# A change to a kernel

A Trainium2 kernel in raw Bass. Each change is traced through the code before it is run; then its result is given, and at the end why.

## The inputs

From the reference program:

~~~python
D_MODEL = 1024
BATCH = 1
SEQ = 512
DEPTH = 1
RET_HEADS = 4
RET_DK = 64
RET_DV = 128
RET_CHUNK = 128
DSA_HEADS = 8
DSA_KV_HEADS = 2
DSA_HD = 64
IDX_HEADS = 8
IDX_HD = 64
TOPK_MAX = 256
Q_BLOCK = 128
N_EXPERTS = 32
TOP_K = 4
D_EXPERT = D_MODEL
SWIGLU_LIMIT = 7.0
SWIGLU_ALPHA = 1.702
MOE_BLOCK = 128
EPS = 1e-6
RET_W = RET_HEADS * RET_DV
DSA_W = DSA_HEADS * DSA_HD
MIX_W = RET_W + DSA_W
IN_SPLITS = (RET_HEADS * RET_DK,
             RET_HEADS * RET_DK,
             RET_W,
             RET_W,
             DSA_HEADS * DSA_HD,
             DSA_KV_HEADS * DSA_HD,
             DSA_KV_HEADS * DSA_HD,
             IDX_HEADS * IDX_HD,
             IDX_HD,
             IDX_HEADS)
IN_COLS = sum(IN_SPLITS)
kernel_name = 'hybrid_retention_dsa_moe_layer'
_drawn_inputs = setup_inputs
def setup_inputs(seed: int = 0) -> dict:
    key = jax.random.key(seed)
    ks = jax.random.split(key, 16)
    f32 = jnp.float32
    def nrm(k, shape, scale):
        return jax.random.normal(k, shape, f32) * scale
    return {
        'x': nrm(ks[0], (BATCH, SEQ, D_MODEL), 1.0),
        'c': nrm(ks[1], (BATCH, D_MODEL), 1.0),
        'ada_w': nrm(ks[2], (DEPTH, D_MODEL, 6 * D_MODEL), 0.5 * D_MODEL ** -0.5),
        'ada_b': nrm(ks[3], (DEPTH, 6 * D_MODEL), 0.02),
        'norm1_g': 1.0 + nrm(ks[4], (DEPTH, D_MODEL), 0.02),
        'w_in': nrm(ks[5], (DEPTH, D_MODEL, IN_COLS), D_MODEL ** -0.5),
        'mix_scale': 1.0 + nrm(ks[6], (DEPTH, MIX_W), 0.02),
        'w_o': nrm(ks[7], (DEPTH, MIX_W, D_MODEL), MIX_W ** -0.5),
        'norm2_g': 1.0 + nrm(ks[8], (DEPTH, D_MODEL), 0.02),
        'router_w': nrm(ks[9], (DEPTH, D_MODEL, N_EXPERTS), D_MODEL ** -0.5),
        'router_b': nrm(ks[10], (DEPTH, N_EXPERTS), 0.01),
        'w_gu': nrm(ks[11], (DEPTH, N_EXPERTS, D_MODEL, 2 * D_EXPERT), D_MODEL ** -0.5),
        'b_gu': nrm(ks[12], (DEPTH, N_EXPERTS, 2 * D_EXPERT), 0.01),
        'w_down': nrm(ks[13], (DEPTH, N_EXPERTS, D_EXPERT, D_MODEL), D_EXPERT ** -0.5),
        'b_down': nrm(ks[14], (DEPTH, N_EXPERTS, D_MODEL), 0.01),
        'final_g': 1.0 + nrm(ks[15], (D_MODEL,), 0.02),
    }
def setup_inputs(seed=0):
    import zlib
    import numpy as np
    out = dict(_drawn_inputs(seed))
    spreads = {}
    factors = {'norm1_g': 3.105,
     'mix_scale': 6.937,
     'norm2_g': 11.527,
     'router_b': 21.462,
     'b_gu': 43.538,
     'b_down': 180.167,
     'final_g': 22.802}
    for name, (base, spread) in spreads.items():
        noise = np.random.default_rng([zlib.crc32(name.encode()), seed]).standard_normal(out[name].shape)
        drawn = base * np.exp(spread * noise) if base else spread * noise
        out[name] = __import__('jax').numpy.asarray(drawn.astype(out[name].dtype))
    for name, factor in factors.items():
        out[name] = (out[name] * factor).astype(out[name].dtype)
    return out
~~~

## The kernel

This version passes the check below. Parts that the changes do not touch are left out, as marked.

~~~python
import math
from contextlib import ExitStack
import numpy as np
import concourse.bass as bass
from concourse import mybir
ALU = mybir.AluOpType
ACT = mybir.ActivationFunctionType
AX = mybir.AxisListType
F32 = mybir.dt.float32
F32R = mybir.dt.float32r
BF16 = mybir.dt.bfloat16
I32 = mybir.dt.int32
U32 = mybir.dt.uint32
P = 128
D = 1024
S = 512
T = S // P
# ... lines 18 to 23 left out
E = 32
K = 4
# ... lines 26 to 37 left out
SLOT = 2048
SLOTS = 6
RING = 12
# ... lines 41 to 43 left out
GU, DN = 8, 4
CHUNKS = GU + DN
PARTS = 4
HALF = SLOT // 2
AHEAD = 4
# ... lines 49 to 51 left out
A_IQ = A_IK + 1
# ... lines 53 to 67 left out
AFTER_MIX = ["o00", "o01", "o10", "o11", "o20", "l0", "o21", "l1", "c0", "o30", "l2", "c1", "o31", "c2", "l3", "c3"]
SMALL = [name for name in AFTER_MIX if name[0] != "o"]
D_ = {name: D_WO + n for n, name in enumerate(AFTER_MIX)}
W_HALVES = 24
KEY_COLS = HD + IH
def parts_through(h):
# ... lines 74 to 86 stand in the diff
LOAD_RANK = [ORDER[:p].count("H") if m == "H" else N_WIDE + ORDER[:p].count("L") for p, m in enumerate(ORDER)]
def wide(i):
    return i >= E or ORDER[i] == "H"
def chunk_wide(n):
    i, c = divmod(n + DN, CHUNKS)
    if n < GU:
# ... lines 93 to 107 left out
def build(nc, x, c, ada_w, ada_b, norm1_g, w_in, mix_scale, w_o, norm2_g, router_w, router_b,
# ... lines 109 to 112 left out
    w_gu, b_gu, w_down, b_down = w_gu[0], b_gu[0], w_down[0], b_down[0]
# ... lines 114 to 117 left out
    b_rows_dram = nc.dram_tensor("b_rows_parts", (4, E, 256), F32, kind="Internal").ap()
    gate_dram = nc.dram_tensor("gate_rows", (S * K, 1), F32, kind="Internal").ap()
    ctx = ExitStack()
    with ctx:
        def sb(name, shape, dt=F32):
            return ctx.enter_context(nc.sbuf_tensor(name, shape, dt))
        def sem(name):
            return ctx.enter_context(nc.semaphore(name))
        banks = ctx.enter_context(nc.psum_tensor("bank", [P, 4096], F32))
        bank = [banks[:, 512 * i:512 * i + 512] for i in range(8)]
        ring = sb("ring", [P, SLOTS * SLOT])
        xs = sb("xs", [P, T, D])
# ... lines 130 to 132 left out
        def view(at, *dims):
            n = int(np.prod(dims))
            assert at + n <= AREA, (at, dims)
            v = area[:, at:at + n]
            if len(dims) == 2:
                v = v.rearrange("p (a b) -> p a b", a=dims[0])
            if len(dims) == 3:
                v = v.rearrange("p (a b c) -> p a b c", a=dims[0], b=dims[1])
            return v
# ... lines 142 to 180 left out
        uc = view(11264, D)
        ys = view(12288, D)
        upper = view(15360, 512)
        last_upper = view(13824, 512)
# ... lines 185 to 187 left out
        beyond = view(15888, NARROW)
        sg = view(13312, D)
        act = view(17408, D)
        g2_row = view(9216, D)
# ... lines 192 to 198 stand in the diff
        dist = sb("dist", [P, S])
        future = sb("future", [P, S])
        iota_p = dist[:, 0:P]
        after = dist[:, P:2 * P]
# ... lines 203 to 253 left out
        with ExitStack() as first:
            h_lo = first.enter_context(nc.sbuf_tensor("h_lo", [P, KD, S], F32R))
            h_hi = first.enter_context(nc.sbuf_tensor("h_hi", [P, KD, S], F32R))
            beyond_h = -(-nc.sbuf_base // 32) * 32
        ring_more = sb("ring_more", [P, 2 * SLOT])
        b_raw = bias_parts[:, 0:512]
        b_part = bias_parts[:, 768:768 + 3 * 256].bitcast(BF16).rearrange("p (j n) -> p j n", j=3)
        with ExitStack() as second:
# ... lines 262 to 275 stand in the diff
        gate_rows = routes[:, 640:768]
        hotC = routes[:, 512:640].rearrange("p (n e) -> p n e", e=E)
        hot32 = routes[:, 1024:1152].rearrange("p (t e) -> p t e", e=E)
        gate, gate_last = future[:, 65:66], future[:, 67:68]
# ... lines 280 to 287 left out
        landed = [sem(f"landed{i}") for i in range(SLOTS)]
        raw_in = [sem(f"raw_in{i}") for i in range(RING)]
        hi_ready, lo_ready, chunk_used = sem("hi_ready"), sem("lo_ready"), sem("chunk_used")
        bias_used, upper_moved, order_consts = sem("bias_used"), sem("upper_moved"), sem("order_consts")
# ... lines 292 to 333 left out
        b_rows_stored, b_rows_in = sem("b_rows_stored"), sem("b_rows_in")
        one_hot_cleared = sem("one_hot_cleared")
        b_down_in, b_down_ready, gate_of_ready = sem("b_down_in"), sem("b_down_ready"), sem("gate_of_ready")
        rows_left, gate_t_full, gate_t_ready = sem("rows_left"), sem("gate_t_full"), sem("gate_t_ready")
        sum_full, rows_added = sem("sum_full"), sem("rows_added")
        xt_full, xt_taken, at_full = sem("xt_full"), sem("xt_taken"), sem("at_full")
        ahi_ready, alo_ready = sem("ahi_ready"), sem("alo_ready")
        up_ready, glu_ready, act_ready, y_ready = sem("up_ready"), sem("glu_ready"), sem("act_ready"), sem("y_ready")
# ... lines 342 to 361 left out
        def raw(s):
            return chunk_raw[s][:]
# ... lines 364 to 383 left out
        class Opening:
            def __init__(self, i):
                self.i, self.n0 = i, CHUNKS * i
            def at(self, c):
                return self.n0 + c
            def raw_slot(self, c):
                return c
            def landed(self, c):
                return raw_in[c], self.i * 16 + 16
        class Later:
            def __init__(self, i):
                self.i = i
            def at(self, c):
                return self.i * CHUNKS + (c - DN)
            def raw_slot(self, c):
                return (c - DN) % RING
            def landed(self, c):
                return raw_in[self.raw_slot(c)], self.i * 16 + (16 if c >= DN else 0)
        def rows_of(t):
            rows = ring[:, t * K * D:(t + 1) * K * D] if t < T - 1 else ring_more[:]
# ... lines 404 to 414 left out
        def _(sp):
# ... lines 416 to 420 left out
            for t in range(T):
                sp.dma_start(xs[:, t, :], x[t * P:(t + 1) * P, :]).then_inc(x_in[t], 16)
            def load(n, dst, src):
                sp.dma_start(dst, src).then_inc(landed[n % SLOTS], 16)
# ... lines 425 to 436 left out
            def w_in_load(i, n):
                if i == 0:
                    load(n, wcols(n, KEY_COLS), win[:, :, 2816:2888])
                elif i in (4, 5):
                    d = wcols(n)
                    for a in range(2):
                        for b in range(2):
# ... lines 444 to 446 left out
                            if (a, b) == (1, 1):
                                q.then_inc(landed[n % SLOTS], 16)
# ... lines 449 to 467 left out
            def gu_chunk(period, c, e):
                s = period.raw_slot(c)
                sp.dma_start(raw(s), w_gu[e, c * P:(c + 1) * P, :]).then_inc(raw_in[s], 16)
            def down_chunk(period, c, q, e):
                s = period.raw_slot(c)
                src = w_down[e, 2 * q * P:(2 * q + 2) * P, :].rearrange("(p k) n -> p k n", k=2)
                sp.dma_start(raw(s).rearrange("p (k n) -> p k n", k=2), src).then_inc(raw_in[s], 16)
            def raw_free(period, c):
                sp.wait_ge(chunk_used, period.at(c) - (RING - 1))
            def up_bias(i, e):
                if not isinstance(i, int) or i >= E:
                    sp.wait_ge(bias_used, i)
                elif i > 1:
                    sp.wait_ge(bias_used, i - 1)
                bias_g = bias_of(i)
                for g in range(4):
                    sp.dma_start(bias_g[32 * g:32 * g + 3, :],
                                 bias_g_dram[g, e, :, :]).then_inc(bias_landed(i)[0], 16)
# ... lines 486 to 518 left out
            def down_chunks(i, e_before):
                period = Later(i)
                for q in range(DN):
                    raw_free(period, GU + q)
                    down_chunk(period, GU + q, q, e_before)
            def closing(i, e_before):
                period = Later(i)
# ... lines 526 to 550 stand in the diff
                opening(E, e_first)
                with sp.Fori(E + 1, ITEMS) as i:
                    e = sp.value_load(over_i[0:1, bass.ds(i - E, 1)], min_val=0, max_val=E - 1)
                    e_before = sp.value_load(over_i[0:1, bass.ds(i - (E + 1), 1)], min_val=0, max_val=E - 1)
                    gate_up_chunks(i, e)
                    down_chunks(i, e_before)
# ... lines 557 to 566 stand in the diff
                sp.dma_start(xs[:, t, :], sum_dram[t * P:(t + 1) * P, :]).then_inc(y_in[t], 16)
            for n in range(2 * T):
                t, cols = n // 2, half_cols(n)
                sp.wait_ge(out_ready, n + 1)
                sp.dma_start(out[t * P:(t + 1) * P, cols], xs[:, t, cols]).then_inc(out_done, 16)
            sp.wait_ge(out_done, 16 * 2 * T)
        @block.gpsimd
        def _(pool):
# ... lines 575 to 654 left out
            for t in range(T):
# ... lines 656 to 658 left out
                pool.dma_start(sum_dram[t * P:(t + 1) * P, :],
                               xs[:, t, :]).then_inc(first_half_stored if t < 2 else sum_stored, 16)
# ... lines 661 to 670 left out
            for g in range(4):
                rows = slice(32 * g, 32 * g + 32)
# ... lines 673 to 675 left out
            pool.dma_start(b_rows_dram.rearrange("g e n -> (g e) n"), b_down_cols).then_inc(b_rows_stored, 16)
# ... lines 677 to 694 left out
            def add_rows(i, before, rows, early=False):
                if not early:
                    pool.wait_ge(y_ready, i + 1)
# ... lines 698 to 700 left out
                if early:
                    pool.wait_ge(y_ready, i + 1)
                pool.wait_ge(aidx_ready, 1)
                pool.indirect_dma_start(out=sum_dram,
                                        out_offset=bass.IndirectOffsetOnAxis(ap=aidx[:, 0:1], axis=0),
                                        in_=rows, in_offset=None, bounds_check=last_token, oob_is_err=False,
                                        compute_op=ALU.add).then_inc(scattered, 16)
# ... lines 708 to 723 left out
            def closing(i):
                store(i, slice(i - 1, i))
                pool.wait_ge(scattered, i * 16)
# ... lines 727 to 751 left out
        def _(a):
# ... lines 753 to 757 left out
            def copy(dst, src, scale=1.0):
                return nc.scalar.activation(dst, src, ACT.Copy, scale=scale)
# ... lines 760 to 803 left out
            copy(ikT[0:HD, :], abank(A_IK)[0:HD, :]).then_inc(key_copied, 1)
            copy(iwT, abank(A_IK)[HD:KEY_COLS, :]).then_inc(act_taken, 1)
# ... lines 806 to 834 left out
            def rows_out_of_bank(half):
                a.wait_ge(rest_used, KD * (half + 1))
                copy(mrow[:, half, :], bank[7][:]).then_inc(mrow_ready, 1)
# ... lines 838 to 861 left out
            for h in range(RH):
# ... lines 863 to 867 left out
                copy(ro[:, :, h, :], b[:].rearrange("p (t e) -> p t e", t=T)).then_inc(ro_taken, 1)
# ... lines 869 to 887 left out
            def normal(t):
# ... lines 889 to 893 left out
                copy(xn2[:, t, :], xs[:, t, :], ri[:, t:t + 1]).then_inc(xn2_ready, 1)
# ... lines 895 to 910 left out
            def hi(period, c):
                n = period.at(c)
                a.wait_ge(*period.landed(c))
                if not isinstance(n, int) or n >= MAIN_CHUNKS:
                    a.wait_ge(chunk_used, n - (PARTS - 1))
                elif splits_before(n) >= PARTS:
                    a.wait_ge(chunk_used, SPLIT_CHUNKS[splits_before(n) - PARTS] + 1)
                copy(e_hi[:, c % PARTS, :], raw(period.raw_slot(c))).then_inc(hi_ready, 1)
# ... lines 919 to 928 left out
            def x_parts(i):
                for half in range(2):
                    a.wait_ge(xt_full, i * 2 + (half + 1))
                    for q in range(4):
                        k = 4 * half + q
                        last = affine(xgT[:, k, :], bank[6 + half][:, q * P:(q + 1) * P], a2[:, k:k + 1],
                                      modB[:, k:k + 1])
                    last.then_inc(xt_taken, 1)
                    if isinstance(i, int) and not wide(i):
                        continue
                    a.wait_ge(xt_taken, i * 2 + (half + 1))
                    copy(x_hi[:, 4 * half:4 * half + 4, :], xgT[:, 4 * half:4 * half + 4, :]).then_inc(xhi_ready, 1)
            def act_parts(i):
                for half in range(2):
                    a.wait_ge(at_full, i * 2 + (half - 1))
                    if isinstance(i, int) and not wide(i - 1):
                        copy(actT[:, 2 * half:2 * half + 2, :],
                             bank[6 + half][:, 0:256].rearrange("p (k n) -> p k n", k=2)).then_inc(ahi_ready, 1)
                        continue
                    copy(act_hi[:, 4 * half:4 * half + 4, :],
                         bank[6 + half].rearrange("p (k n) -> p k n", k=4)).then_inc(ahi_ready, 1)
            def glu(i, full):
                a.wait_ge(chunk_used, full)
                w = 512 if isinstance(i, int) and not wide(i) else 1024
                nc.scalar.activation(sg[:, 0:w], banks[:, 0:w], ACT.Gelu_apprx_sigmoid).then_inc(glu_ready, 1)
            def upper_rows(i):
                if not wide(i - 1):
                    a.wait_ge(chunk_used, Later(i).at(CHUNKS))
                    copy(upper[0:NARROW, :], bank[4][NARROW:P, :]).then_inc(upper_moved, 1)
            def first_opening():
# ... lines 959 to 971 left out
                a.wait_ge(chunk_used, period.at(GU))
                copy(x_hi[:, 0:4, :], xgT[:, 0:4, :]).then_inc(xhi_ready, 1)
                glu(0, period.at(GU))
                copy(x_hi[:, 4:8, :], xgT[:, 4:8, :]).then_inc(xhi_ready, 1)
# ... lines 976 to 985 left out
            def steady(i):
                period, after = Later(i), Later(i + 1)
                act_parts(i)
                for c in range(PARTS, CHUNKS):
                    hi(period, c)
                glu(i, period.at(GU))
# ... lines 992 to 997 stand in the diff
                if wide(i):
                    for c in range(PARTS, GU):
                        hi(period, c)
                early = GU if not wide(i - 1) else CHUNKS if wide(i) else GU + 2
# ... lines 1002 to 1020 stand in the diff
            hi(Opening(0), 2)
            a.wait_ge(bias_stored, 16)
            hi(Opening(0), 3)
            x_parts(0)
            a.wait_ge(gate_diff, 1)
            nc.scalar.activation(gates[:], dgate[:], ACT.Exp).then_inc(gate_exp, 1)
# ... lines 1027 to 1039 stand in the diff
                    hi(Opening(E), c)
                opening(E)
                with a.Fori(E + 1, ITEMS) as i:
                    steady(i)
                closing(ITEMS)
            nc.scalar.activation(nmax[:, 0, 0:1], epsc[:], ACT.Sqrt)
            for t in range(T):
                a.wait_ge(rows_added, t + 1)
# ... lines 1048 to 1051 left out
        def _(pe):
# ... lines 1053 to 1062 left out
            def have(n):
                pe.wait_ge(landed[n % SLOTS], 16 * (n // SLOTS + 1))
            pe.wait_ge(consts_ready, 1)
            pe.wait_ge(small_in, 16 * 5)
            pe.transpose(abank(A_VEC)[:, 0:72], vec_in, ident[0:72, 0:72]).then_inc(act_full, 1)
# ... lines 1068 to 1114 left out
            def by_feature(j, h, width=P, steps=range(KD)):
# ... lines 1116 to 1125 left out
                rows = slice(P if A_IQ <= j < A_IQ + 4 else 0, S)
# ... lines 1127 to 1171 left out
            def by_token(o, h, t):
                pair, rows = slice(h % AHEAD, h % AHEAD + 2), slice(t * P, (t + 1) * P)
# ... lines 1174 to 1391 left out
            def table_turned():
                pe.wait_ge(table_in, 1)
                pe.transpose(bank[5][:, 0:P], tabT, ident[:]).then_inc(table_full, 1)
# ... lines 1395 to 1417 left out
            def x_turn(i, half):
                for q in range(4):
# ... lines 1420 to 1429 stand in the diff
                if isinstance(i, int) and not wide(i - 1):
                    turn_narrow(half)
                    return
                pairs = act.rearrange("p (q f k) -> p q k f", q=DN, k=2)
                for q in range(4):
                    mm = pe.transpose(bank[6 + half][:, q * P:(q + 1) * P], pairs[:, 2 * half + q // 2, q % 2, :],
                                      ident[:])
                mm.then_inc(at_full, 1)
            def gate_up(period):
# ... lines 1439 to 1448 left out
                for b in range(4):
                    rows = slice(32 * b, 32 * b + 3)
                    mm = pe.matmul(bank[b][:], ones_b[rows, :], bias_g[rows, :], start=True, stop=False)
                mm.then_inc(bias_used, 1)
                for c in range(GU):
# ... lines 1454 to 1464 left out
                    for b in range(4):
                        lo = chunk_lo[period.raw_slot(c)][:, b * 512:b * 512 + 512]
                        mm = pe.matmul(bank[b][:], x_hi[:, c, :], lo, start=False, stop=(c == GU - 1))
                    mm.then_inc(chunk_used, 1)
                    if i is 0:
                        beside_first(c)
                    if i is 1 and c == 0:
# ... lines 1472 to 1478 stand in the diff
                pe.wait_ge(up_ready, i)
                pe.wait_ge(glu_ready, i)
                bias_g = bias_of(i)
                for g in range(4):
                    rows, half = slice(32 * g, 32 * g + 3), slice(NARROW * (g % 2), NARROW * (g % 2) + NARROW)
                    mm = pe.matmul(bank[g // 2][half, :], ones_b[rows, 0:NARROW], bias_g[rows, :], start=True,
# ... lines 1485 to 1492 stand in the diff
                                       start=False, stop=(c == GU - 1))
                    mm.then_inc(chunk_used, 1)
            def down_narrow(period, c0, out, turned, between=None):
                i = period.i
                pe.wait_ge(y_ready, i)
                pe.wait_ge(ahi_ready, i * 2)
                for n in range(DN):
                    pe.wait_ge(*period.landed(c0 + n))
                    w = raw(period.raw_slot(c0 + n))
                    for k in range(2):
                        left = turned[:, 2 * (n % 2) + k, NARROW * (n // 2):NARROW * (n // 2) + NARROW]
                        for q in range(2):
                            mm = pe.matmul(out[NARROW * q:NARROW * q + NARROW, :], left,
                                           w[:, k * D + q * 512:k * D + q * 512 + 512],
                                           start=(n == 0 and k == 0), stop=(n == DN - 1 and k == 1))
                    mm.then_inc(chunk_used, 1)
                    if between is not None and n == 2:
                        between()
            def down(period, c0, between=None):
                i = period.i
                if isinstance(i, int) and not wide(i - 1):
                    down_narrow(period, c0, bank[4], actT, between)
                    return
                pe.wait_ge(y_ready, i)
                pe.wait_ge(alo_ready, wides_before(i) * 2)
                for n in range(DN):
                    c = c0 + n
                    pe.wait_ge(hi_ready, splits_before(period.at(c)) + 1)
                    for k in range(2):
                        kk = 2 * n + k
                        for q in range(2):
                            cols = slice(k * D + q * 512, k * D + q * 512 + 512)
                            hi = e_hi[:, c % PARTS, cols]
                            pe.matmul(bank[4 + q][:], act_hi[:, kk, :], hi, start=(kk == 0), stop=False)
                            pe.matmul(bank[4 + q][:], act_lo[:, kk, :], hi, start=False, stop=False)
                    pe.wait_ge(lo_ready, splits_before(period.at(c)) + 1)
                    for k in range(2):
                        kk = 2 * n + k
                        for q in range(2):
                            cols = slice(k * D + q * 512, k * D + q * 512 + 512)
                            lo = chunk_lo[period.raw_slot(c)][:, cols]
                            mm = pe.matmul(bank[4 + q][:], act_hi[:, kk, :], lo, start=False, stop=(kk == KD - 1))
                    mm.then_inc(chunk_used, 1)
                    if between is not None and n == 2:
# ... lines 1537 to 1543 stand in the diff
                    for _ in range(8):
                        pe.matmul(bank[5][:], zeros[:, 0:P], zeros[:], start=True, stop=True)
                    return
# ... lines 1547 to 1550 left out
            def turned_taken(i, half):
                if isinstance(i, int) and not wide(i - 1):
                    pe.wait_ge(ahi_ready, i * 2 + (half - 1))
                else:
                    pe.wait_ge(alo_ready, wides_before(i - 1) * 2 + (half + 1))
            def steady(i):
                period = Later(i)
                if i is not 1:
                    pe.wait_ge(act_ready, i)
                    act_turn(i, 0)
                    act_turn(i, 1)
                if isinstance(i, int) and not wide(i):
                    gate_up_narrow(period)
                else:
                    gate_up(period)
                pe.wait_ge(gathered, i * 16 + 16)
                for half in range(2):
# ... lines 1568 to 1585 stand in the diff
                act_turn(i, 1)
                down(Later(i), 0)
            for _ in range(14):
                pe.matmul(bank[0][:], zeros[:, 0:P], zeros[:], start=True, stop=True)
            opening(0)
            pe.wait_ge(tables_ready, 1)
            steady(1)
            for i in range(2, E - 1):
# ... lines 1594 to 1603 stand in the diff
                pe.wait_ge(y_ready, E + 1)
                opening(E)
                with pe.Fori(E + 1, ITEMS) as i:
# ... lines 1607 to 1632 stand in the diff
            steps = [0]
            def done(ins):
                steps[0] += 1
                ins.then_inc(dve_step, 1)
                v.wait_ge(dve_step, steps[0])
            tt, ts, stt = nc.vector.tensor_tensor, nc.vector.tensor_scalar, nc.vector.scalar_tensor_tensor
            v.wait_ge(csig_ready, 1)
            tt(sc_c[:], cs[:], csig[:], ALU.mult).then_inc(silu_ready, 1)
# ... lines 1641 to 1657 left out
            for k in range(KD):
                if k == 2:
                    w_lo_part(2)
                if k < H_DVE:
                    v.wait_ge(act_taken, A_HT + k + 1)
                    ts(h_whole[k], hbank(k)[:], a1[:, k:k + 1], modA[:, k:k + 1], ALU.mult,
                       ALU.add).then_inc(h_copied, 1)
# ... lines 1665 to 1667 left out
                tt(h_lo[:, k, :], h_whole[k], h_hi[:, k, :].bitcast(F32), ALU.subtract).then_inc(h_lo_ready, 1)
            for h in range(3, 10):
                w_lo_part(h)
            for n in range(3 * IH):
# ... lines 1672 to 1675 left out
                stt(out=o, in0=rel[:, n % 3, 0:w], scalar=iw[:, t, h:h + 1],
                    in1=future[:, S - w:S] if h == 0 else o, op0=ALU.mult, op1=ALU.add).then_inc(rel_added, 1)
# ... lines 1678 to 1682 left out
            def x_rest_half(i, half):
                v.wait_ge(xhi_ready, wides_before(i) * 2 + (half + 1))
                at = slice(4 * half, 4 * half + 4)
                tt(x_lo[:, at, :], xgT[:, at, :], x_hi[:, at, :].bitcast(F32), ALU.subtract).then_inc(xlo_ready, 1)
# ... lines 1687 to 1689 left out
            def act_rest(i):
                for half in range(2):
                    v.wait_ge(ahi_ready, i * 2 + (half - 1))
# ... lines 1693 to 1713 left out
            for t in range(T):
                v.wait_ge(rgsig_ready, t + 1)
                tt(rgs[:, t, :], dbank(D_RG + t)[:], rsig[:, t, :], ALU.mult).then_inc(dve_taken, 1)
            def gate_rows():
                v.wait_ge(g_bias_in, 64)
                v.wait_ge(mrow_ready, 3)
                for half in range(2):
                    at = slice(64 * half, 64 * half + 64)
                    tt(g_vals[at, :], mrow[at, half, :], g_vals[at, :], ALU.add).then_inc(g_ready, 1)
# ... lines 1723 to 1755 left out
            def residual(t, q):
# ... lines 1757 to 1759 left out
                tt(tmp, dbank(j)[:], g_row[:, q * 512:(q + 1) * 512], ALU.mult).then_inc(dve_taken, 1)
                v.wait_ge(dve_taken, j + 1)
                tt(o, o, tmp, ALU.add).then_inc(x2_ready, 1)
# ... lines 1763 to 1774 left out
            def mix_columns(t, first, b, taken):
                tt(hT[:, first:first + 4, t * P:(t + 1) * P], b.rearrange("p (k n) -> p k n", n=P),
                   vecT[:, 64 + first:68 + first].unsqueeze(2).broadcast_to((P, 4, P)), ALU.mult).then_inc(taken, 1)
# ... lines 1778 to 1816 left out
            def choose(t):
                j = D_[f"l{t}"]
                v.wait_ge(dve_full, j + 1)
                tt(lgt[:, t, :], dbank(j)[:, 0:E], rb[:], ALU.add).then_inc(dve_taken, 1)
# ... lines 1821 to 1827 left out
                nc.vector.tensor_reduce(hot32[:, t, :], o.rearrange("p k e -> p e k"), AX.X,
                                        ALU.add).then_inc(hot_ready, 1)
# ... lines 1830 to 1865 left out
            v.wait_ge(dve_full, D_["c0"] + 1)
# ... lines 1867 to 1883 left out
            tt(dgate[:], top8[:, :, 0:K], top8[:, :, 0:1].broadcast_to((P, T, K)), ALU.subtract).then_inc(gate_diff, 1)
# ... lines 1885 to 1928 left out
            tt(gates[:], gates[:], ri[:, 0:T].unsqueeze(2).broadcast_to((P, T, K)), ALU.mult).then_inc(gates_ready, 1)
# ... lines 1930 to 1938 left out
            def clip(i, full):
                v.wait_ge(chunk_used, full)
                w = 512 if isinstance(i, int) and not wide(i) else 1024
                ts(uc[:, 0:w], banks[:, w:2 * w], LIMIT + 1.0, 1.0 - LIMIT, ALU.min, ALU.max).then_inc(up_ready, 1)
            def swiglu(i):
                v.wait_ge(up_ready, i + 1)
                v.wait_ge(glu_ready, i + 1)
                w = 512 if isinstance(i, int) and not wide(i) else 1024
                stt(out=act[:, 0:w], in0=sg[:, 0:w], scalar=GLU_TOP, in1=uc[:, 0:w], op0=ALU.min,
                    op1=ALU.mult).then_inc(act_ready, 1)
            def narrow_rows(rows, sums, moved, scale, count):
                n = slice(0, NARROW)
                stt(out=rows[n, 0:512], in0=sums[n, :], scalar=scale[n, :], in1=g2_row[n, 0:512], op0=ALU.mult,
                    op1=ALU.mult)
                v.wait_ge(upper_moved, count)
                stt(out=rows[n, 512:1024], in0=moved[n, :], scalar=scale[n, :], in1=g2_row[n, 512:1024], op0=ALU.mult,
                    op1=ALU.mult).then_inc(y_ready, 1)
# ... lines 1956 to 1962 stand in the diff
                v.wait_ge(gate_in, i * 16)
                if i is not 1:
                    v.wait_ge(scattered, (i - 1) * 16)
                if isinstance(i, int) and not wide(i - 1):
                    narrow_rows(ys, bank[4], upper, gate, narrows_before(i))
                    return
                stt(out=ys, in0=banks[:, 2048:3072], scalar=gate, in1=g2_row, op0=ALU.mult,
                    op1=ALU.mult).then_inc(y_ready, 1)
# ... lines 1971 to 2001 left out
            def mixed(i):
# ... lines 2003 to 2013 left out
                clip(i, period.at(GU))
                if wide(i):
                    for c in held:
                        lo(period, c)
                swiglu(i)
# ... lines 2019 to 2025 stand in the diff
                rows_out(i, period.at(CHUNKS))
            def gate_sums():
                v.wait_ge(gates_ready, 1)
                done(tt(hot, hot, gates.rearrange("p t k -> p (t k)").unsqueeze(2).broadcast_to((P, T * K, E)),
# ... lines 2030 to 2034 left out
            def last_one_hot():
                done(nc.vector.tensor_copy(last_token_of[:, 4:5], tok_i[:, E - 1:E]))
                for t in range(T):
                    done(ts(last_token_of[:, t:t + 1], last_token_of[:, 4:5], -float(P * t), None, ALU.add))
                for t in range(T):
                    ts(one_hot[:, t, :], iota_p, last_token_of[:, t:t + 1], None, ALU.is_equal)
            def closing(i):
                act_rest(i)
# ... lines 2043 to 2053 stand in the diff
                x_rest(E)
                for c in range(PARTS):
# ... lines 2056 to 2060 left out
                nc.vector.memset(one_hot, 0.0).then_inc(one_hot_cleared, 1)
                v.wait_ge(one_hot_cleared, 1)
            def final(t):
                v.wait_ge(last_root, t + 1)
                done(nc.vector.reciprocal(ri[:, t:t + 1], rt[:, t:t + 1]))
                for n in (2 * t, 2 * t + 1):
                    o = xs[:, t, half_cols(n)]
                    stt(out=o, in0=o, scalar=ri[:, t:t + 1], in1=fg_row[:, half_cols(n)], op0=ALU.mult,
                        op1=ALU.mult).then_inc(out_ready, 1)
# ... lines 2070 to 2077 stand in the diff
                if t + 1 < T:
                    add_rows_of(t + 1)
                v.wait_ge(rows_added, t + 1)
# ... lines 2081 to 2099 left out
~~~

## The check

Each version is built for the chip and then run in the instruction-level simulator with its race detector on. The run must end, and the outputs must be finite and agree with the reference within bounds. A version can fail by a data race, a semaphore race, a deadlock, NaN or inf, wrong values, a read of memory that it has not written, or a refusal by the build. The simulator fills memory that was never written with NaN and refuses most reads of bytes that still belong to an earlier tile.

## Change 1, to the kernel above

~~~diff
--- before.py
+++ after.py
@@ -74,13 +74,13 @@
     return max(h, 1)
 PAIRS = [(q, 4 + (q ^ 1)) for q in range(4)]
 STEPS = 4 * T
-SUM_BANKS = [2, 4, 6, 0]
+SUM_BANKS = [(2, 3), (5, 7), (0, 1), (4, 6)]
 TURN_LAG, VALUE_LAG = 2, 3
 OUT_UNITS = [(t, n, two) for t in range(T) for n in range(4) for two in range(2)]
 BESIDE = [1 if 4 <= i < STEPS else 2 if i >= STEPS else 0 for i in range(STEPS + VALUE_LAG)]
 ORDER = "HH" + "LHLHLHHLHLHLHHLHLHLHHLHLHHLHLL"
 NARROW = 64
-assert len(ORDER) == E and ORDER[:2] == "HH" and ORDER[-1] == "L"
+assert len(ORDER) == E and ORDER[:2] == "HH" and ORDER[-2:] == "LL"
 N_WIDE = ORDER.count("H")
 N_NARROW = E - N_WIDE
 assert (N_WIDE - 1) * (CAP + 1) > S * K
@@ -192,7 +192,7 @@
         fg_row = view(10240, D)
         bias_pair = [view(at, 256).bitcast(BF16) for at in (14336, 15952)]
         b_down_cols = view(14592, 256)
-        one_hot, ys_last = view(17408, T, P), uc
+        ys_last = uc
         ones_b = view(15104, P // 2).bitcast(BF16)
         ident = sb("ident", [P, P])
         ones = sb("ones", [P, P])
@@ -262,14 +262,15 @@
             hT = second.enter_context(nc.sbuf_tensor("hT", [P, KD, S], F32))
             ro = hT[:, 0:4, :].rearrange("p t (h e) -> p t h e", h=RH)
         last_actT = nc.alloc_sbuf_tensor_at("last_actT", [P, 4, P], F32, offset=-(-nc.sbuf_base // 32) * 32)
+        one_hot = nc.alloc_sbuf_tensor_at("one_hot", [P, T, P], F32, offset=-(-nc.sbuf_base // 32) * 32)[:]
         x_hi = sb("x_hi", [P, KD, P], F32R)
+        b_rows = nc.alloc_sbuf_tensor_at("b_rows", [P, D], F32, offset=-(-nc.sbuf_base // 32) * 32)[:]
         x_lo = sb("x_lo", [P, KD, P], F32R)
         routes = sb("routes", [P, 1736])
         expert_at = sb("expert_at", [1, E], I32)
         tie, load_rank, keep_rows = [nc.alloc_sbuf_tensor_at(name, [P, E], F32, offset=beyond_h + 4 * E * n)[:]
                                      for n, name in enumerate(("tie", "load_rank", "keep_rows"))]
         gate_t = routes[:, 0:128]
-        b_rows = ring[:, 4 * SLOT:4 * SLOT + D]
         last_token_of = routes[:, 768:773]
         hot = routes[:, 0:512].rearrange("p (n e) -> p n e", e=E)
         gate_of = routes[:, 640:768].rearrange("p (t e) -> p t e", e=E)
@@ -526,25 +527,40 @@
                 for q in range(DN):
                     raw_free(period, q)
                     down_chunk(period, q, q, e_before)
+            def down_bias():
+                for t in range(T):
+                    sp.dma_start(b_rows[32 * t:32 * t + 32, :].rearrange("e (g n) -> e g n", g=4),
+                                 b_rows_dram.rearrange("g e n -> e g n")).then_inc(b_rows_in, 16)
+            def last_chunks(i, e, e_before):
+                period = Later(i)
+                for q in range(DN):
+                    raw_free(period, q)
+                    if q == 0:
+                        sp.wait_ge(b_rows_stored, 16)
+                        down_bias()
+                    down_chunk(period, q, q, e_before)
+                for c in range(GU):
+                    raw_free(period, DN + c)
+                    s = period.raw_slot(DN + c)
+                    sp.dma_start(raw(s), w_gu[e, c * P:(c + 1) * P, :]).then_inc(raw_in[s], 16)
             sp.wait_ge(act_taken, A_RV + 2 * T)
             for g in range(4):
                 rows = slice(32 * g, 32 * g + 32)
                 sp.dma_start(b_raw[rows, 0:512], b_gu[:, 512 * g:512 * g + 512]).then_inc(bias_in, 16)
             opening(0, 0)
             e_before, e = 0, 1
-            for i in range(1, E):
+            for i in range(1, E - 1):
                 gate_up_chunks(i, e)
                 if i == 1:
                     down_chunks(i, e_before)
                     sp.wait_ge(tables_ready, 1)
-                if i + 1 < E:
-                    e_next = sp.value_load(expert_at[0:1, i + 1:i + 2], min_val=0, max_val=E - 1)
-                    up_bias(i + 1, e_next)
+                e_next = sp.value_load(expert_at[0:1, i + 1:i + 2], min_val=0, max_val=E - 1)
+                up_bias(i + 1, e_next)
                 if i > 1:
                     down_chunks(i, e_before)
                 e_before, e = e, e_next
-            closing(E, e_before)
-            sp.wait_ge(b_rows_stored, 16)
+            last_chunks(E - 1, e, e_before)
+            closing(E, e)
             n_over = sp.value_load(over_i[0:1, 16:17], min_val=0, max_val=OVER)
             with sp.If(n_over > 0):
                 e_first = sp.value_load(over_i[0:1, 0:1], min_val=0, max_val=E - 1)
@@ -557,10 +573,7 @@
                 e_last = sp.value_load(over_i[0:1, OVER - 1:OVER], min_val=0, max_val=E - 1)
                 closing(ITEMS, e_last)
                 sp.wait_ge(chunk_used, CHUNKS * ITEMS)
-            sp.wait_ge(chunk_used, CHUNKS * (E - 1) + 1)
-            for t in range(T):
-                sp.dma_start(b_rows[32 * t:32 * t + 32, :].rearrange("e (g n) -> e g n", g=4),
-                             b_rows_dram.rearrange("g e n -> e g n")).then_inc(b_rows_in, 16)
+                down_bias()
             sp.wait_ge(all_scattered, 1)
             sp.wait_ge(chunk_used, MAIN_CHUNKS - 2)
             for t in range(T):
@@ -992,6 +1005,19 @@
                 x_parts(i + 1)
                 for c in range(PARTS):
                     hi(after, c)
+            def last_mixed():
+                period = Later(E - 1)
+                act_parts(E - 1)
+                a.wait_ge(chunk_used, period.at(DN))
+                copy(upper[0:NARROW, :], bank[4][NARROW:P, :]).then_inc(upper_moved, 1)
+                a.wait_ge(gate_t_full, 1)
+                copy(gate_t, bank[5][:, 0:P]).then_inc(gate_t_ready, 1)
+                glu(E - 1, period.at(CHUNKS))
+                for half in range(2):
+                    a.wait_ge(at_full, 2 * E + (half - 1))
+                    copy(last_actT[:, 2 * half:2 * half + 2, :],
+                         bank[6][:, 256 * half:256 * half + 256].rearrange("p (k n) -> p k n",
+                                                                           k=2)).then_inc(ahi_ready, 1)
             def mixed(i):
                 period, after = Later(i), Later(i + 1)
                 act_parts(i)
@@ -1002,19 +1028,13 @@
                 for c in range(GU, early):
                     hi(period, c)
                 glu(i, period.at(GU))
-                if i + 1 < E:
-                    x_parts(i + 1)
+                x_parts(i + 1)
                 if wide(i - 1):
                     for c in range(early, CHUNKS):
                         hi(period, c)
-                if i + 1 < E and wide(i + 1):
+                if wide(i + 1):
                     for c in range(PARTS):
                         hi(after, c)
-                if i + 1 == E:
-                    for half in range(2):
-                        a.wait_ge(at_full, 2 * E + (half - 1))
-                        copy(last_actT[:, 2 * half:2 * half + 2, :],
-                             bank[6 + half][:, 0:256].rearrange("p (k n) -> p k n", k=2)).then_inc(ahi_ready, 1)
                 upper_rows(i)
             def closing(i):
                 act_parts(i)
@@ -1027,13 +1047,12 @@
             nc.scalar.activation(nmax[:, 0, 0:1], epsc[:], ACT.Gelu_apprx_sigmoid)
             first_opening()
             a.wait_ge(tables_ready, 1)
-            for i in range(1, E):
+            for i in range(1, E - 1):
                 mixed(i)
             n_over = a.value_load(over_i[0:1, 16:17], min_val=0, max_val=OVER)
-            a.wait_ge(gate_t_full, 1)
-            copy(gate_t, bank[6][:, 0:P]).then_inc(gate_t_ready, 1)
+            last_mixed()
             a.wait_ge(chunk_used, MAIN_CHUNKS)
-            copy(last_upper[0:NARROW, :], bank[0][NARROW:P, :]).then_inc(upper_moved, 1)
+            copy(last_upper[0:NARROW, :], bank[4][NARROW:P, :]).then_inc(upper_moved, 1)
             with a.If(n_over > 0):
                 x_parts(E)
                 for c in range(PARTS):
@@ -1420,10 +1439,11 @@
                     k = 4 * half + q
                     mm = pe.transpose(bank[6 + half][:, q * P:(q + 1) * P], xg[:, k * P:(k + 1) * P], ident[:])
                 mm.then_inc(xt_full, 1)
-            def turn_narrow(half):
+            def turn_narrow(half, out=None):
                 pairs = act[:, 0:512].rearrange("p (q f k) -> p q k f", q=2, k=2)
                 for k in range(2):
-                    mm = pe.transpose(bank[6 + half][:, k * P:(k + 1) * P], pairs[:, half, k, :], ident[:])
+                    o = bank[6 + half] if out is None else out[:, 256 * half:256 * half + 256]
+                    mm = pe.transpose(o[:, k * P:(k + 1) * P], pairs[:, half, k, :], ident[:])
                 mm.then_inc(at_full, 1)
             def act_turn(i, half):
                 pe.wait_ge(xt_taken, i * 2 + (half + 1))
@@ -1472,7 +1492,7 @@
                         pe.wait_ge(act_ready, 1)
                         act_turn(1, 0)
                         act_turn(1, 1)
-            def gate_up_narrow(period):
+            def gate_up_narrow(period, c0=0):
                 i = period.i
                 pe.wait_ge(*bias_landed(i))
                 pe.wait_ge(xt_taken, i * 2 + 2)
@@ -1485,8 +1505,8 @@
                                    stop=False)
                 mm.then_inc(bias_used, 1)
                 for c in range(GU):
-                    pe.wait_ge(*period.landed(c))
-                    w = raw(period.raw_slot(c))
+                    pe.wait_ge(*period.landed(c0 + c))
+                    w = raw(period.raw_slot(c0 + c))
                     for g in range(4):
                         half = slice(NARROW * (g % 2), NARROW * (g % 2) + NARROW)
                         mm = pe.matmul(bank[g // 2][half, :], xgT[:, c, 0:NARROW], w[:, 512 * g:512 * g + 512],
@@ -1537,7 +1557,7 @@
                         between()
             def gate_turn():
                 pe.wait_ge(gate_of_ready, 1)
-                pe.transpose(bank[6][:, 0:P], gate_rows, ident[:]).then_inc(gate_t_full, 1)
+                pe.transpose(bank[5][:, 0:P], gate_rows, ident[:]).then_inc(gate_t_full, 1)
             def opening(i):
                 gate_up(Opening(i))
                 if i == 0:
@@ -1568,18 +1588,28 @@
                     turned_taken(i, half)
                     x_turn(i + 1, half)
                 down(period, GU)
-            def last_act_turn():
-                pe.wait_ge(act_ready, E)
+            def bias_sum(t, half):
+                rows = slice(32 * t, 32 * t + 32)
+                return pe.matmul(bank[SUM_BANKS[t][half]][:], gate_t[rows, :],
+                                 b_rows[rows, half * 512:half * 512 + 512], start=True, stop=False)
+            def first_bias_sums(loads):
+                pe.wait_ge(gate_t_ready, 1)
+                pe.wait_ge(b_rows_in, 64 * loads)
                 for half in range(2):
-                    turned_taken(E - 1, half)
-                    turn_narrow(half)
+                    bias_sum(0, half)
+                    bias_sum(1, half)
             def last_steady():
                 period = Later(E - 1)
                 pe.wait_ge(act_ready, E - 1)
                 act_turn(E - 1, 0)
                 act_turn(E - 1, 1)
-                gate_up_narrow(period)
-                down(period, GU, last_act_turn)
+                down(period, 0, gate_turn)
+                gate_up_narrow(period, DN)
+                first_bias_sums(1)
+                pe.wait_ge(act_ready, E)
+                for half in range(2):
+                    turned_taken(E - 1, half)
+                    turn_narrow(half, bank[6])
             def closing(i):
                 pe.wait_ge(act_ready, i)
                 act_turn(i, 0)
@@ -1594,10 +1624,9 @@
                 steady(i)
             n_over = pe.value_load(over_i[0:1, 16:17], min_val=0, max_val=OVER)
             last_steady()
-            down_narrow(Later(E), 0, bank[0], last_actT, gate_turn)
+            down_narrow(Later(E), 0, bank[4], last_actT)
             with pe.If(n_over > 0):
                 pe.wait_ge(gathered, E * 16)
-                pe.wait_ge(gate_t_ready, 1)
                 for half in range(2):
                     pe.wait_ge(ahi_ready, 2 * E)
                     x_turn(E, half)
@@ -1607,26 +1636,19 @@
                     steady(i)
                 closing(ITEMS)
                 pe.wait_ge(y_ready, ITEMS + 1)
-            pe.wait_ge(gate_t_ready, 1)
-            pe.wait_ge(b_rows_in, 64)
-            pe.wait_ge(y_ready, E)
-            def bias_sum(t, half):
-                rows = slice(32 * t, 32 * t + 32)
-                return pe.matmul(bank[SUM_BANKS[t] + half][:], gate_t[rows, :],
-                                 b_rows[rows, half * 512:half * 512 + 512], start=True, stop=False)
-            for half in range(2):
-                for t in range(T - 1):
-                    bias_sum(t, half)
+                first_bias_sums(2)
+            bias_sum(2, 0)
+            bias_sum(3, 1)
+            bias_sum(2, 1)
             pe.wait_ge(rows_left, 1)
             def last_rows(t):
                 for half in range(2):
-                    mm = pe.matmul(bank[SUM_BANKS[t] + half][:], one_hot[:, t, :],
+                    mm = pe.matmul(bank[SUM_BANKS[t][half]][:], one_hot[:, t, :],
                                    ys_last[:, half * 512:half * 512 + 512], start=False, stop=True)
                 mm.then_inc(sum_full, 1)
             for t in range(T - 1):
                 last_rows(t)
             bias_sum(T - 1, 0)
-            bias_sum(T - 1, 1)
             last_rows(T - 1)
         @block.vector
         def _(v):
@@ -1956,7 +1978,7 @@
             def last_rows_out():
                 v.wait_ge(chunk_used, E * CHUNKS)
                 v.wait_ge(gate_in, E * 16)
-                narrow_rows(ys_last, bank[0], last_upper, gate_last, N_NARROW)
+                narrow_rows(ys_last, bank[4], last_upper, gate_last, N_NARROW)
                 v.wait_ge(y_ready, E + 1)
             def rows_out(i, full):
                 v.wait_ge(chunk_used, full)
@@ -2019,7 +2041,7 @@
                 if not wide(i):
                     for c in held:
                         lo(period, c)
-                if i + 1 < E and wide(i + 1):
+                if wide(i + 1):
                     x_rest(i + 1)
                     for c in range(PARTS):
                         lo(after, c)
@@ -2043,11 +2065,14 @@
                 rows_out(i, i * CHUNKS)
                 v.wait_ge(y_ready, i + 1)
             first_opening()
-            for i in range(1, E):
+            for i in range(1, E - 1):
                 mixed(i)
             n_over = v.value_load(over_i[0:1, 16:17], min_val=0, max_val=OVER)
             gate_sums()
             last_one_hot()
+            rows_out(E - 1, Later(E - 1).at(DN))
+            clip(E - 1, Later(E - 1).at(CHUNKS))
+            swiglu(E - 1)
             last_rows_out()
             with v.If(n_over > 0):
                 v.wait_ge(scattered, E * 16)
@@ -2070,8 +2095,10 @@
             def add_rows_of(t):
                 v.wait_ge(y_in[t], 16)
                 v.wait_ge(sum_full, t + 1)
-                at = 512 * SUM_BANKS[t]
-                tt(xs[:, t, :], xs[:, t, :], banks[:, at:at + 1024], ALU.add).then_inc(rows_added, 1)
+                low, high = SUM_BANKS[t]
+                sums = banks.rearrange("p (n w) -> p n w", w=512)[:, low:high + 1:high - low, :]
+                o = xs[:, t, :].rearrange("p (n w) -> p n w", w=512)
+                tt(o, o, sums, ALU.add).then_inc(rows_added, 1)
             nc.vector.memset(flag[:], 0.0).then_inc(rows_left, 1)
             add_rows_of(0)
             for t in range(T):
~~~

### Trace

**Step 1. The hunks, in order.**
- `SUM_BANKS` becomes pairs (2,3), (5,7), (0,1), (4,6). The assert now wants `ORDER[-2:] == "LL"`.
- `one_hot` leaves the view at 17408, which is also `act`. It becomes a fixed-offset [P,4,128] F32 tensor placed between `last_actT` and `x_hi`.
- `b_rows` leaves the ring for a fixed-offset [P,1024] F32 tensor placed between `x_hi` and `x_lo`.
- SP: `down_bias` and `last_chunks` are new, the loop ends at E-2, and `closing(E, e)` follows. The `down_bias` load is repeated in the overflow branch.
- ACT: `last_mixed` is new. `gate_t` now comes from bank 5, `last_upper` from bank 4, and both `last_actT` halves from bank 6.
- PE: `turn_narrow` takes `out`, `gate_up_narrow` takes `c0`, and `gate_turn` uses bank 5. Item 31 runs down first, then gate/up. Bias sums are split, and the last down goes to bank 4.
- DVE: item 31 is unrolled after `gate_sums` and `last_one_hot`. `add_rows_of` reads a strided bank pair.

**Step 2. Order string.** It ends "HLHLL", so item 29 is the last wide one and items 30 and 31 are narrow. The assert holds.

**Step 3. Chunk numbers.** For `Later(31)`, `at(0)`=368. The new down uses c=0..3, which is 368..371 in slots 8..11 with landed value 496. Gate/up uses c=4..11, which is 372..379 in slots 0..7 with landed value 512. `closing(32)` is 380..383 in slots 8..11 with landed value 512. SP issues in that order and PE consumes in that order, so `chunk_used` passes 372, 380 and 384. ACT and DVE wait for `at(DN)`=372, `at(CHUNKS)`=380 and 384. These agree.

**Step 4. Experts on SP.** At i=30, gate/up of item 30 is loaded, `e_next` is item 31, and down of item 29 follows. After the loop `e_before` is item 30 and `e` is item 31. `last_chunks` loads down of 30 and gate/up of 31, and `closing(E, e)` loads down of 31. All are correct.

**Step 5. Could the new tail deadlock?** PE runs down of item 30. After n=2 it calls `gate_turn`, which waits on `gate_of_ready`. DVE reaches `gate_sums` right after `mixed(30)`, before any wait on item 31. ACT waits for 372, copies `upper`, waits on `gate_t_full`, and copies to `gate_t`. DVE's `rows_out(31)` waits for 372 and for `upper_moved`. PE's gate/up needs `up_ready` 31 and `glu_ready` 31, both from item 30. `first_bias_sums(1)` needs `gate_t_ready` and 64 on `b_rows_in`. SP issues those four loads before its first `last_chunks` chunk, once `b_rows_stored` is 16. The pool store stands before its item loop, though its own waits are left out. No printed cycle appears.

**Step 6. Is `b_rows` free when loaded?** It has 1024 x 4 = 4096 bytes and starts where `x_lo` starts, also 8 x 128 x 4 = 4096 bytes. SP has waited `chunk_used` >= 368-11 = 357. Gate/up of item 29 ends at count 352. That is the last non-overflow read of `x_lo`, so the load is ordered. The overflow branch reuses `x_lo`, and `down_bias` reloads after `chunk_used` reaches `CHUNKS * ITEMS`; PE then waits for 128. Closed.

**Step 7. Bank 4 reuse.** `down_narrow(Later(E), 0, bank[4], last_actT)` waits `y_ready` >= 32. `last_rows_out` waits for 33 after its own increment, so `rows_out(31)` gives 32. `narrow_rows` waits `upper_moved` before that increment, so both readers of bank 4 are finished.

**Step 8. Early bias sums.** Banks 2 and 3 are not written by the narrow items 30 and 31. Bank 5 was the gate turn, read before `gate_t_ready`. Bank 7's item-30 act turn was copied before `ahi_ready` 62, which `down_narrow` awaited. Banks 0 and 1 are read by `glu` and `clip` of item 31. PE waits `act_ready` 32, which follows both, before `bias_sum(2, ...)`. Bank 4 and bank 6 are written by `bias_sum(3, 0)` and `bias_sum(3, 1)`. The latter follows the `ahi_ready` 64 wait, while the former follows `rows_left`. Ordered.

**Step 9. Last turn into one bank.** Both halves now go to bank 6, columns 0:256 and 256:512. After half 0, `at_full` is 63 and ACT may run `copy(last_actT[:, 0:2...], bank[6][:, 0:256])`. Does PE hold half 1 for that read? `turned_taken(31, 1)` waits `ahi_ready` >= 62, already met by item 30's copies. So nothing orders the half-1 transposes against the ACT read of the same bank and quadrants. The bytes differ, but the Trainium skill's page on PSUM says that a TensorE write beside a ScalarE read in one bank and quadrant collides whatever the columns. This is a real hazard. Whether it is reported depends on overlap and on the detector working by bank rather than by byte.

**Step 10. Where does `one_hot` lie?** The two lines are
`last_actT = nc.alloc_sbuf_tensor_at("last_actT", [P, 4, P], F32, offset=-(-nc.sbuf_base // 32) * 32)` and
`one_hot = nc.alloc_sbuf_tensor_at("one_hot", [P, T, P], F32, offset=-(-nc.sbuf_base // 32) * 32)[:]`.
No `sb(...)` stands between them. An explicit offset is used here to overlay later tensors, as with `b_rows` over `x_lo`. If such a call leaves `sbuf_base` alone, which that overlay use implies, both get the same offset. Each is 4 x 128 x 4 = 2048 bytes, so they coincide completely at the start of `x_hi`.

**Step 11. Are their lifetimes disjoint?** DVE writes `one_hot` in `last_one_hot`, before `rows_out(31)`, `clip` and `swiglu(31)`. `swiglu(31)` raises `act_ready` to 32, PE turns, and `at_full` reaches 63 and 64. ACT then writes `last_actT` over all four 128-column blocks. That is after the one-hot writes on every schedule. PE reads `last_actT` in `down_narrow(Later(E), ...)`, and later `last_rows` reads `one_hot[:, t, :]`. With no overflow items nothing rewrites `one_hot`; its memset is in the overflow branch. The stationary operand is then item 31's transposed activations. Previously `one_hot` was written after the final turn and shared no bytes with `last_actT`.

**Step 12. What kind of failure follows?** The overwriting is ordered through `act_ready` and `at_full`, so the byte conflict itself is not a race. All the bytes are written and finite. Unless the simulator refuses the read of bytes last written through `last_actT`, each token's sum gains a product of activations and item-31 rows instead of one selected row, which would be far from the reference.

**Step 13. Remaining place.** `add_rows_of` forms `low:high+1:high-low`. For (2,3) this is 2:4:1, for (5,7) 5:8:2, and for (4,6) 4:7:2. Each gives two banks, shaped [P,2,512] like `o`, with only one PSUM input. Legal.

**Step 14. Weighing.** Unless that read is refused, the shared bytes of `one_hot` and `last_actT` corrupt the final sums on every schedule without overflow, given overlay allocation. The bank-6 pairing is a possible earlier stop if collisions are checked by bank. The corruption ranks first, so wrong values are expected, with a data race as the main alternative.

Verdict before the run: it gives wrong values (chance of passing: 13 in 100).

### Result

The version failed with a data race.

~~~text
PsumBankConflict: PSUM bank conflict (core 0): Activation READ(bank) and the earlier PE WRITE(bank) both use PSUM bank 6, partitions 0-31, and nothing orders them: the earlier instruction is PE instruction #5255 and engine Activation is only synchronized with PE instructions through #5253.
Prior Instruction I-12675 :  PE Matmult out=[dt.float32@bank_set+3456:[[4096, 128], [1, 128]]] in=[dt.float32@ident_set:[[128, 128], [1, 128]], dt.float32@area_set+17665:[[18432, 128], [2, 128]]] start_tensor_calc=True stop_tensor_calc=True is_transpose=True tile_size=(128, 128) tile_position=(0, 0)  update:S[at_full]++1
Current Instruction I-5818 : ACT Activation wait:S[at_full]>=63 out=[dt.float32@last_actT_77_set:[[512, 128], [1, 256]]] in=[dt.float32@bank_set+3072:[[4096, 128], [1, 256]], 0, 1, 0] func=ActivationFunctionType.Copy  update:S[ahi_ready]++1
~~~

## Trying a fix

Step 9 found it: PE #5255 is the last half-1 transpose into bank 6, while ACT's half-0 copy waits only for `at_full` 63, reached by #5253. Waiting for 64 before either copy supplies the order. Steps 10 and 11's shared bytes also need `one_hot` moved 2048 bytes.

~~~diff
--- before.py
+++ after.py
@@ -263,5 +263,6 @@
             ro = hT[:, 0:4, :].rearrange("p t (h e) -> p t h e", h=RH)
         last_actT = nc.alloc_sbuf_tensor_at("last_actT", [P, 4, P], F32, offset=-(-nc.sbuf_base // 32) * 32)
-        one_hot = nc.alloc_sbuf_tensor_at("one_hot", [P, T, P], F32, offset=-(-nc.sbuf_base // 32) * 32)[:]
+        one_hot = nc.alloc_sbuf_tensor_at("one_hot", [P, T, P], F32,
+                                          offset=-(-nc.sbuf_base // 32) * 32 + 4 * 4 * P)[:]
         x_hi = sb("x_hi", [P, KD, P], F32R)
         b_rows = nc.alloc_sbuf_tensor_at("b_rows", [P, D], F32, offset=-(-nc.sbuf_base // 32) * 32)[:]
@@ -1014,6 +1015,6 @@
                 copy(gate_t, bank[5][:, 0:P]).then_inc(gate_t_ready, 1)
                 glu(E - 1, period.at(CHUNKS))
+                a.wait_ge(at_full, 2 * E)
                 for half in range(2):
-                    a.wait_ge(at_full, 2 * E + (half - 1))
                     copy(last_actT[:, 2 * half:2 * half + 2, :],
                          bank[6][:, 256 * half:256 * half + 256].rearrange("p (k n) -> p k n",
~~~

`at_full` 64 covers both turns, and PE reaches it without any of these copies; its next write to bank 6 follows `ahi_ready` 64. `one_hot` then fills the second 2048 bytes of the 4096-byte `x_hi`, last read for item 29 outside overflow. The remaining risks are left-out waits around the reordered item 31 and whether the strided read of banks 5 and 7 is taken to touch bank 6. Passing is likelier than not. Chance of passing: 77 in 100.

The patched version passed the check.

The run confirms that the version passes with both edits, but it tests neither alone and was not on a chip. The patch cures the fault: both copies of bank 6 now follow both turns. It gives up the overlap of the half-0 copy with the half-1 turn. Another place to mend is the half-1 turn: bank 0 is free once `act_ready` is 32, and `down_narrow` waits for `ahi_ready` 64 before `bias_sum(2, 0)` writes there.

## Why change 1 failed

The deciding rule is in the message and in the Trainium skill's page on PSUM: two engines must not use one bank and quadrant at once, whatever the columns. The first kernel put the halves in `bank[6 + half]`, so separate banks protected the same waits.

By that page, a chip whose accesses overlapped would raise `PSUM_COLLISION`, and the read would mostly return wrong data. Such an overlap was not run.

The trace in hindsight. Step 9 found the exact pair, then left its report to "whether it is reported depends on overlap and on the detector working by bank rather than by byte". Step 14 repeated that as "a possible earlier stop". Missing order was enough for the message; the timing of the overlap did not have to be guessed, and step 9 had itself quoted the rule by bank. Its ranking should have followed from event order. The ACT read that creates `last_actT` comes before `down_narrow` and before `last_rows` could use a damaged `one_hot`, so the conflict is met first on every schedule.

The overlay in steps 10 to 12 is likely real: two tensors of 2048 bytes at one offset expression. The patched version does not have it, since it adds `4 * 4 * P`, which is 2048, to the offset of `one_hot`. The wrong values forecast from the overlay were not run. The chunk and semaphore counts in steps 3 and 6 recount correctly.

To carry over. When a change moves two pipelined halves from separate PSUM banks into one, check that the read of the first half and the writes of the second are ordered, one way or the other, wherever they share a quadrant of that bank, even at disjoint columns. A pair left unordered there is a failure in its own right, ranked by where it falls in the event order.
